# Block of gated FFNs around a convolution and chunked-scan mixer, with norms

A Trainium2 kernel in Tile, and a series of changes to it. Each change is traced through the code, then its result is given.

The kernel works on two halves of 512 tokens and multiplies matrices block-wise with sums and differences of blocks, each operand split into a high and a low float32r part so that `mm3` issues three matmuls and then one `tick()`. `run_tasks` issues loads and weight preparation a fixed number of tasks ahead of the runs, and `later` queues work that falls due after a number of ticks. In the mixer, generators are interleaved: `build` and the scans form the main stream, while `pump` advances `rest` (the gate and short-convolution units) and `late_convs` supplies the remaining convolutions. Intermediate results such as `qkv_dr`, `y_dr` and `h2_dr` pass through DRAM tiles, and `mix_out` adds the two mixer parts onto the residual. Tile derives the semaphores from the reads and writes of each tile in the order in which the code emits them, so a read emitted before its write is not ordered after it.

## The inputs

The reference program's inputs, by name, type and shape:

~~~text
x: float32 [1, 1024, 1024]
ffn1_norm: float32 [1, 1024]
ffn1_w_in: float32 [1, 1024, 5632]
ffn1_w_out: float32 [1, 2816, 1024]
mix_norm: float32 [1, 1024]
w_mix_in: float32 [1, 1024, 3592]
conv_short_w: float32 [1, 3, 512]
conv_out_norm: float32 [1, 512]
gdn_conv_w: float32 [1, 4, 1536]
gdn_A_log: float32 [1, 4]
gdn_dt_bias: float32 [1, 4]
gdn_out_norm: float32 [1, 128]
w_mix_out: float32 [1, 1024, 1024]
ffn2_norm: float32 [1, 1024]
ffn2_w_in: float32 [1, 1024, 5632]
ffn2_w_out: float32 [1, 2816, 1024]
final_norm: float32 [1024]
~~~

## The kernel

This version passes the check below. Parts that the changes do not touch are left out, as marked.

~~~python
from contextlib import ExitStack
import concourse.bass as bass
import concourse.tile as tile
from concourse import mybir
from concourse._compat import with_exitstack
F32 = mybir.dt.float32
F32R = mybir.dt.float32r
AF = mybir.ActivationFunctionType
ALU = mybir.AluOpType
P = 128
D = 1024
T = 1024
KT = D // P
KH = KT // 2
HALF = 512
NH = T // HALF
FF = 2816
NJ = FF // P
NK = NJ // 2
HEADS = 4
C = 128
NCH = T // C
CPH = NCH // NH
EPS = 1e-6
SLOTS = 56
RAWS = 8
WBUFS = 7
TEMPS = 16
AHEAD_PREP, AHEAD_LOAD = 4, 9
BLK = 32
NB = C // BLK
PACE = (2.7, 2.05)
EARLY = 5
C_ID, C_LE, C_GT, C_ONE = 0, 128, 256, 384
C_IND = 512
C_PN = C_IND + 2
C_PP = C_PN + 8
NCONST = C_PP + 8
V_N = {"ffn1": 0, "mix": 8, "ffn2": 16, "final": 24}
V_CS = 32
V_CO = V_CS + 12
V_GC = V_CO + 4
V_AL = V_GC + 48
V_DT = V_AL + 4
V_GN = V_DT + 4
NVEC = V_GN + 1
# ... lines 47 to 65 left out
):
    nc = tc.nc
    PS = bass.MemoryType.PSUM
    const = ctx.enter_context(tc.tile_pool(name="const", bufs=1))
    dram = ctx.enter_context(tc.tile_pool(name="dram", bufs=1, space=bass.MemoryType.DRAM))
    wp = ctx.enter_context(tc.tile_pool(name="wp", bufs=1))
    xp = ctx.enter_context(tc.tile_pool(name="xp", bufs=1))
    def slot(dt, name):
        return xp.tile([P, HALF], dt, name=name, tag="s", bufs=SLOTS)
    def raw_tile(name="raw"):
        return wp.tile([P, HALF], F32, name=name, tag="raw", bufs=RAWS)
    def tt_tile(name):
        return wp.tile([P, HALF], F32, name=name, tag="tt", bufs=4)
# ... lines 79 to 82 left out
    def split(src, alloc, names=("hi", "lo")):
        hi = alloc(F32R, names[0])
        lo = alloc(F32R, names[1])
        tc.keep_in_program_order(nc.scalar.copy(out=hi, in_=src))
        nc.vector.tensor_tensor(out=lo, in0=src, in1=hi.bitcast(F32), op=ALU.subtract)
        return hi, lo
    def wsplit(src):
        return split(src, lambda dt, name: wp.tile([P, HALF], dt, name=name, tag=name, bufs=WBUFS), ("whi", "wlo"))
# ... lines 91 to 93 left out
    def task(run=None, prep=None, load=None):
        tasks.append((load, prep, run))
    def run_tasks(to=None, between=None):
        to = len(tasks) if to is None else to
        while done_to[2] < to:
            stage = 2
            if done_to[1] < min(done_to[2] + AHEAD_PREP + 1, len(tasks)):
                stage = 0 if done_to[0] < min(done_to[1] + AHEAD_LOAD - AHEAD_PREP + 1, len(tasks)) else 1
            f = tasks[done_to[stage]][stage]
            done_to[stage] += 1
            if f is not None:
                f()
            if stage < 2:
                continue
            if between is not None:
                between()
    scope = {}
    def psum(tag="ps"):
        bufs = {"ps": 8, "mm": 4, "aux": 4}[tag]
        return scope["ps"].tile([P, 512], F32, name=f"ps_{tag}", tag=tag, bufs=bufs)
    def temp4(dt, name):
        return scope["temp"](dt, name)
    def temp(dt, name):
        return temp4(dt, name)[:, 3:HALF + 3]
    vs = const.tile([P, NVEC], F32, name="vs")
    nc.scalar.dma_start(out=vs, in_=vec)
    cs = const.tile([P, NCONST], F32, name="cs")
    nc.scalar.dma_start(out=cs, in_=cst)
    early = const.tile([P, 1], F32, name="early")
# ... lines 123 to 131 left out
    def vcol(i):
        return vs[:, i:i + 1]
    def heads(ap):
        return ap.rearrange("p (h i) -> p h i", h=HEADS)
    def over_heads(ap):
        return ap.unsqueeze(1).broadcast_to([ap.shape[0], HEADS, ap.shape[1]])
    def along(ap, n=P):
        return ap.unsqueeze(2).broadcast_to([P, ap.shape[1], n])
    count, queue = [0], []
    def later(n, f):
        queue.append((count[0] + n, f))
    def tick():
        count[0] += 1
        due = [f for n, f in queue if n <= count[0]]
        queue[:] = [e for e in queue if e[0] > count[0]]
        for f in due:
            f()
    def mm3(ps, whi, wlo, xhi, xlo, start, stop):
        nc.tensor.matmul(out=ps, lhsT=whi, rhs=xhi, start=start, stop=False, skip_group_check=True)
        nc.tensor.matmul(out=ps, lhsT=whi, rhs=xlo, start=False, stop=False, skip_group_check=True)
        nc.tensor.matmul(out=ps, lhsT=wlo, rhs=xhi, start=False, stop=stop, skip_group_check=True)
        tick()
    def prod(ps, w, xs, start):
        for k in range(KH):
            ks = slice(k * P, (k + 1) * P)
            mm3(ps, w[0][:, ks], w[1][:, ks], xs[k][0], xs[k][1], start and k == 0, k == KH - 1)
    class Norm:
        def __init__(self, hh, bank="ps"):
            self.hh, self.acc, self.rb, self.bank, self.waiting = hh, None, None, bank, []
        def square(self, d, eng=None):
            sq = temp(F32, "sq") if self.acc is not None else slot(F32, "nacc")
            nc.scalar.activation(out=sq, in_=self.hh[d], func=AF.Square)
            if self.acc is not None:
                (eng or nc.gpsimd).tensor_tensor(out=self.acc, in0=self.acc, in1=sq, op=ALU.add)
            else:
                self.acc = sq
        def factor(self, total):
            ms = const.tile([P, 4], F32, name="ms", tag="ms", bufs=2)
            nc.vector.tensor_scalar(out=ms, in0=total, scalar1=1.0 / D, scalar2=EPS, op0=ALU.mult, op1=ALU.add)
            self.rs = const.tile([P, 4], F32, name="rs", tag="rs", bufs=4)
            nc.gpsimd.tensor_tensor(out=self.rs, in0=ms, in1=pneg[:, 0:4], op=ALU.pow)
        def reduce(self):
            cp = psum(self.bank)
            for b in range(4):
                tc.keep_in_program_order(
                    nc.tensor.matmul(out=cp[:, b:b + 1], lhsT=self.acc[:, b * P:(b + 1) * P], rhs=ones[:, 0:1],
                                     start=True, stop=True))
            self.factor(cp[:, 0:4])
        def by_tokens(self, src):
            tot = const.tile([P, 8], F32, name="tot", tag="tot", bufs=2)
            for i, tile_ in enumerate(src):
                tc.keep_in_program_order(
                    nc.scalar.activation(out=tile_, in_=tile_, func=AF.Square, accum_out=tot[:, i:i + 1]))
            tv = tot.rearrange("p (b i) -> p b i", i=2)
            both = const.tile([P, 4], F32, name="both", tag="both", bufs=2)
            nc.vector.tensor_tensor(out=both, in0=tv[:, :, 0], in1=tv[:, :, 1], op=ALU.add)
            self.factor(both)
        def spread(self, pinned=True):
            self.rb = psum(self.bank)
            for b in range(4):
                ins = nc.tensor.matmul(out=self.rb[:, b * P:(b + 1) * P],
                                       lhsT=self.rs[:, b:b + 1].broadcast_to([P, P]),
                                       rhs=ident, start=True, stop=True)
                tc.keep_in_program_order(ins)
            for f in self.waiting:
                f()
        def after(self, n, m):
            later(n, self.reduce)
            later(n + m, self.spread)
        def then(self, f):
            if self.rb is None:
                self.waiting.append(f)
            else:
                f()
    class Blocks:
        def __init__(self, h, which):
            self.h, self.g = h, V_N[which]
            self.s4 = []
            self.b = {n: [None] * KH for n in ("A11", "A12", "S1", "nS2", "S3", "S4", "A22")}
        def gain(self, d):
            return vcol(self.g + d)
        def norm1(self, rb, d):
            hd_ = self.h[0][d]
            nc.vector.scalar_tensor_tensor(out=hd_, in0=hd_, scalar=self.gain(d), in1=rb,
                                           op0=ALU.mult, op1=ALU.mult)
        def split1(self, d):
            self.b["A11" if d < KH else "A12"][d % KH] = split(self.h[0][d], slot)
        def begin2(self, k):
            h2 = self.h[1]
            tc.keep_in_program_order(
                nc.scalar.activation(out=h2[k], in_=h2[k], func=AF.Copy, scale=self.gain(k)))
            nc.vector.scalar_tensor_tensor(out=h2[k], in0=h2[k + KH], scalar=self.gain(k + KH), in1=h2[k],
                                           op0=ALU.mult, op1=ALU.add)
        def sums(self, part, rb):
            h, b = self.h, self.b
            if part == 0:
                for k in range(KH):
                    s1, s2 = h[1][k], h[0][k]
                    nc.vector.tensor_tensor(out=s1, in0=s1, in1=rb, op=ALU.mult)
                    nc.vector.tensor_tensor(out=s2, in0=s2, in1=s1, op=ALU.subtract)
                    b["S1"][k] = split(s1, slot)
                    b["nS2"][k] = split(s2, slot)
            if part == 1:
                for k in range(KH):
                    a22, s2 = h[1][k + KH], h[0][k]
                    nc.vector.scalar_tensor_tensor(out=a22, in0=a22, scalar=self.gain(k + KH), in1=rb,
                                                   op0=ALU.mult, op1=ALU.mult)
                    s4 = temp(F32, "s4")
                    self.s4.append(s4)
                    pool_tt(s4, h[0][k + KH], s2, ALU.add)
                    nc.vector.tensor_tensor(out=s2, in0=s2, in1=a22, op=ALU.add)
                    b["S3"][k] = split(s2, slot)
            if part == 2:
                for k in range(KH):
                    b["A22"][k] = split(h[1][k + KH], slot)
                for k in range(KH):
                    b["S4"][k] = split(self.s4[k], slot)
    class Pair:
        def __init__(self, x, srcs, first, done):
            self.x, self.srcs, self.first, self.done = x, srcs, first, done
            self.r, self.t, self.w, self.pinned = {}, {}, {}, False
        def get(self, *names):
            for n in names:
                row, col_ = int(n[1]) - 1, int(n[2]) - 1
                self.r[n] = load(self.srcs[col_][:, row * HALF:(row + 1) * HALF])
        def ready(self, n, src=None):
            self.w[n] = wsplit(self.r[n] if src is None else src)
# ... lines 259 to 262 left out
        def run_p1(self):
            self.x_ps = psum()
            prod(self.x_ps, self.w.pop("B11"), self.x.b["A11"], True)
            self.copy_p1()
        def copy_p1(self):
            self.p1 = temp4(F32, "p1")
            ins = nc.scalar.copy(out=self.p1[:, 3:HALF + 3], in_=self.x_ps)
            if self.pinned:
                tc.keep_in_program_order(ins)
        def run_p2(self):
            prod(self.x_ps, self.w.pop("B21"), self.x.b["A12"], False)
            self.done("C11", self.first(self.x_ps))
        def head1(self):
            return self.run_p1, lambda: self.ready("B11"), lambda: self.get("B11")
        def head2(self):
            return self.run_p2, lambda: self.ready("B21"), lambda: self.get("B21")
        def both(self, k):
            if k == 0:
                self.z, self.y = psum(), psum()
            ks = slice(k * P, (k + 1) * P)
            for ps, t, s in ((self.z, "T1", "S1"), (self.y, "T2", "nS2")):
                w = self.w[t]
                mm3(ps, w[0][:, ks], w[1][:, ks], *self.x.b[s][k], k == 0, k == KH - 1)
            if k == KH - 1:
                self.w.pop("T1"), self.w.pop("T2")
                self.u2 = temp4(F32, "u2")
                nc.vector.tensor_tensor(out=self.u2[:, 3:HALF + 3], in0=self.y, in1=self.p1[:, 3:HALF + 3], op=ALU.add)
# ... lines 290 to 324 left out
    def all_pairs(pairs, x, norm2, between={}):
        norm2.then(lambda: x.sums(0, norm2.rb))
        for a in (0, 2):
            products = list(zip(*(p.body() for p in pairs[a:a + 2])))
            if a == 0:
                for one, two in zip(*products[:2]):
                    task(None, one[1], one[2])
                    task(None, two[1])
                for k in range(KH):
                    task(lambda k=k: [p.both(k) for p in pairs[:2]])
            for n, two in enumerate(products):
                if a == 0 and n == 1:
                    task(lambda: norm2.then(lambda: x.sums(2, norm2.rb)),
                         lambda: norm2.then(lambda: x.sums(1, norm2.rb)))
                if a > 0 or n > 1:
                    for t in two:
                        task(*t)
            if a in between:
                task(between[a])
        for i in range(4, len(pairs)):
            body = list(pairs[i].body())
            if EARLY <= i + 1 < len(pairs):
                body[2:2] = [pairs[i + 1].head1()]
                body[4:4] = [pairs[i + 1].head2()]
            for t in body:
                task(*t)
    def gate_pair(x, w_in, j, gs, store):
        t = {}
        def first(ps):
            c = temp4(F32, "c11")
            nc.scalar.activation(out=c[:, 3:HALF + 3], in_=ps, func=AF.Silu)
            return c
        def done(n, tile_):
            t[n] = tile_[:, 3:HALF + 3]
            if n == "C21":
                nc.scalar.activation(out=t[n], in_=t[n], func=AF.Silu)
            other = {"C11": "C12", "C12": "C11", "C21": "C22", "C22": "C21"}[n]
            if other in t:
                hf = 0 if n in ("C11", "C12") else 1
                g = t["C12"] if hf == 0 else t["C22"]
                nc.vector.tensor_tensor(out=g, in0=g, in1=t["C21" if hf else "C11"], op=ALU.mult)
                gs[j, hf] = g
                store(j, hf)
        return Pair(x, (w_in[j, 0], w_in[j, 1]), first, done)
    G_BLOCKS = ("A11", "A12", "A22", "S1", "nS2", "S3", "S4")
    def ffn_in(x, norms, w_in, name, start=None):
        gs = {}
        g_dr = {n: [dram.tile([P, HALF], F32, name=f"{name}{n}{k}") for k in range(NK)] for n in G_BLOCKS}
        def put(n, k, g):
            nc.sync.dma_start(out=g_dr[n][k], in_=g)
        def store(j, hf):
            k = j // 2
            if hf == 0:
                put("A11" if j % 2 == 0 else "A12", k, gs[j, 0])
            elif j % 2:
                put("A22", k, gs[j, 1])
            if j % 2 and (j, 0) in gs and (j, 1) in gs:
                a11, a12, a21, a22 = gs[j - 1, 0], gs[j, 0], gs[j - 1, 1], gs[j, 1]
                s = {}
                def make(n, p, q, op):
                    s[n] = temp(F32, n)
                    pool_tt(s[n], p, q if q is not None else s[{"nS2": "S1", "S4": "nS2"}[n]],
                            op)
                    put(n, k, s[n])
                for i, args in enumerate((("S1", a21, a22, ALU.add), ("nS2", a11, None, ALU.subtract),
                                          ("S3", a11, a21, ALU.subtract), ("S4", a12, None, ALU.add))):
                    later(8 + 5 * i, lambda args=args: make(*args))
        pairs = [gate_pair(x, w_in, j, gs, store) for j in range(NJ)]
        if start is None:
            early_heads(pairs[:EARLY])
        else:
            start(pairs)
        all_pairs(pairs, x, norms[1])
        return g_dr
    def early_heads(pairs):
        for p in pairs:
            task(*p.head1())
        for p in pairs:
            task(*p.head2())
    def ffn_out(acc, fill, g_dr, w_out, t1_done, t2_done, by_tile=False):
        tsum = {}
        rows = {"B11": (0, 0), "B12": (0, 1), "B21": (1, 0), "B22": (1, 1)}
        def get(n, k):
            row, c = rows[n]
            return load(w_out[2 * k + row][:, c * HALF:(c + 1) * HALF])
        def step(banks, a, b, k, start, held=None):
            r, ops = {}, {}
            more = ("B12",) if b in ("B11", "B22") else ()
            def loads():
                r["x"] = load(g_dr[a][k])
                for n in {"T1": (), "T3": (), "nT2": ("B22",), "T4": ("B21",)}.get(b, (b,) + more):
                    r[n] = get(n, k)
# ... lines 417 to 419 left out
            def ready():
                if b == "B11":
                    tsums("T1", r["B12"], r["B11"], ALU.subtract)
                if b == "B22":
                    tsums("T3", r["B22"], r["B12"], ALU.subtract)
                if b == "nT2":
                    tsums("nT2", tsum["T1", k], r["B22"], ALU.subtract)
                if b == "T4":
                    t = tsum[b, k] = tsum.pop(("nT2", k))
                    pool_tt(t, t, r["B21"], ALU.add)
                ops["x"] = split(r["x"], temp, ("ghi", "glo"))
                ops["w"] = wsplit(tsum[b, k] if b[0] != "B" else r[b])
            def run():
                if start and k == 0:
                    banks[:] = [psum() for _ in range(KH)]
                for d in range(KH):
                    one(d, k == NK - 1)
# ... lines 437 to 442 left out
            else:
                held.append(one)
                task(None, ready, loads)
        def product(banks, a, b, start, *to, then=None, after=None, by_tile=False):
            held = []
            for k in range(NK):
# ... lines 449 to 475 left out
    def scoped(stack, name, temps=0):
        scope["sb"] = stack.enter_context(tc.tile_pool(name=name, bufs=1))
        scope["ps"] = stack.enter_context(tc.tile_pool(name=name + "ps", bufs=1, space=PS))
        scope["temp"] = lambda dt, n: scope["sb"].tile([P, HALF + 4], dt, name=n, tag="t", bufs=temps)
# ... lines 480 to 486 left out
    h_dr = [[dram.tile([P, HALF], F32, name=f"h_dr{hf}{d}") for d in range(KT)] for hf in range(NH)]
    with ExitStack() as stack:
# ... lines 489 to 491 left out
        def by_tokens(hf):
            tiles = []
            for b in range(KH):
                for i in range(2):
                    tiles.append(slot(F32, "xtok"))
                    tc.keep_in_program_order(nc.sync.dma_start(out=tiles[-1], in_=xtok[hf, b][:, i, :]))
            return tiles
        def get_x(hf, *ds):
            for d in ds:
                tc.keep_in_program_order(nc.sync.dma_start(out=h[hf][d], in_=xT[hf, d]))
        def first_heads(pairs):
            early = pairs[:EARLY]
            four = early[:4]
            for p in early:
                p.pinned = True
            rows1 = by_tokens(0)
            for k in range(KH):
                get_x(0, k)
                early[k].get("B11")
            get_x(0, *range(KH, KT))
            norms[0].by_tokens(rows1)
            norms[0].spread()
            for p in four:
                p.x_ps = psum()
                p.ready("B11")
            def first(k):
                x.norm1(norms[0].rb, k)
                x.split1(k)
            def run(k):
                for p in four:
                    w, ks = p.w["B11"], slice(k * P, (k + 1) * P)
                    mm3(p.x_ps, w[0][:, ks], w[1][:, ks], *x.b["A11"][k], k == 0, k == KH - 1)
                if k == KH - 1:
                    for p in four:
                        p.w.pop("B11")
                        p.copy_p1()
            for k in range(KH):
                first(k)
            rows2 = []
            def then():
                for d in range(KH, KT):
                    first(d)
                norms[1].by_tokens(rows2)
            def then2():
                for k in range(KH):
                    x.begin2(k)
            for k in range(KH):
                task(lambda k=k: run(k))
            task(*early[4].head1())
            task(*early[0].head2())
            task(None, then, lambda: rows2.extend(by_tokens(1)))
            task(*early[1].head2())
            task(None, None, lambda: get_x(1, 0, 4, 1, 5))
            task(*early[2].head2())
            task(norms[1].spread, then2, lambda: get_x(1, 2, 6, 3, 7))
            task(*early[3].head2())
            task(*early[4].head2())
# ... lines 549 to 569 left out
        rb2 = const.tile([P, HALF], F32, name="rb2")
        nm[1].then(lambda: nc.scalar.copy(out=rb2, in_=nm[1].rb))
        wba = const.tile([P, 12, 8], F32, name="wba")
        nc.sync.dma_start(out=wba[:, 0:KT, :], in_=w_ba)
        nc.vector.tensor_tensor(out=wba[:, KT:12, :], in0=wba[:, KH:KT, :], in1=wba[:, 0:KH, :], op=ALU.subtract)
        wba2 = const.tile([P, 12, 16], F32R, name="wba2")
        nc.scalar.copy(out=wba2[:, :, 0:8], in_=wba)
        nc.vector.tensor_tensor(out=wba2[:, :, 8:16], in0=wba, in1=wba2[:, :, 0:8].bitcast(F32), op=ALU.subtract)
        ba = const.tile([P, NCH, 8], F32, name="ba")
# ... lines 579 to 587 left out
        def finish_ba(hf, bas):
# ... lines 589 to 593 left out
            bl = const.tile([P, CPH, 8], F32, name="bl", tag="bl", bufs=1)
# ... lines 595 to 599 left out
        def small(name, n=NCH * HEADS):
            return const.tile([P, n], F32, name=name, tag=name)
# ... lines 602 to 635 left out
        qkv_dr = [[dram.tile([P, HEADS, HALF], F32, name=f"qkv_dr{g}{hf}") for hf in range(NH)] for g in range(3)]
        v_dr = [dram.tile([P, HALF + 3], F32, name=f"v_dr{n}") for n in range(HEADS)]
        u_dr = [dram.tile([P, HALF + 3], F32, name=f"u_dr{n}") for n in range(12)]
        def conv4(n, hf, u, acc):
            wc = V_GC + 4 * n
            nc.scalar.activation(out=acc, in_=u[:, 3:HALF + 3], func=AF.Copy, scale=vcol(wc + 3))
            for i in range(3):
                nc.vector.scalar_tensor_tensor(out=acc, in0=u[:, i:i + HALF], scalar=vcol(wc + i), in1=acc,
                                               op0=ALU.mult, op1=ALU.add)
            nc.scalar.activation(out=acc, in_=acc, func=AF.Silu)
            nc.sync.dma_start(out=qkv_dr[n // HEADS][hf][:, n % HEADS, :], in_=acc)
        def qkv_pair(n):
            us = {}
            def first(ps):
                u = temp4(F32, "u")
                nc.scalar.copy(out=u[:, 3:HALF + 3], in_=ps)
                return u
            def done(name, tile_):
                us[name] = tile_
                i = int(name[2]) - 1
                t1, t2 = (us.get(f"C{hf}{i + 1}") for hf in (1, 2))
                if t1 is not None and t2 is not None:
                    nc.scalar.copy(out=t2[:, 0:3], in_=t1[:, HALF:HALF + 3])
                    nc.sync.dma_start(out=u_dr[n + i], in_=t2[:, 0:HALF + 3])
                    nc.gpsimd.memset(t1[:, 0:3], 0.0)
                    if n < 2 * HEADS + 2:
                        conv4(n + i, 0, t1, temp(F32, "cv"))
                    else:
                        nc.sync.dma_start(out=v_dr[n + i - 2 * HEADS], in_=t1[:, 0:HALF + 3])
            return Pair(xm, (w_qkv[n], w_qkv[n + 1]), first, done)
        pairs = [qkv_pair(n) for n in (4, 6, 0, 2, 8, 10)]
        early_heads(pairs[:EARLY])
# ... lines 668 to 681 left out
    z_dr = [dram.tile([P, HEADS, HALF], F32, name=f"z_dr{hf}") for hf in range(NH)]
    y_dr = [[[dram.tile([P, 2, HALF], F32, name=f"y_dr{part}{hf}{pr}") for pr in range(2)]
             for hf in range(NH)] for part in range(2)]
    with ExitStack() as stack:
        scoped(stack, "mx")
        mx = scope["sb"]
        def halo(dt, name):
            return mx.tile([P, HALF + 4], dt, name=name, tag="halo", bufs=3)
# ... lines 690 to 699 left out
        def rings(**counts):
            n = 0
            for name, b in counts.items():
                ring[name] = gd_tiles[n:n + b]
                n += b
        def gt_tile(name, bufs=None):
            if name not in ring:
                return mx.tile([P, HEADS * P], F32, name=name, tag=name, bufs=bufs)
            used[name] = used.get(name, -1) + 1
            return ring[name][used[name] % len(ring[name])]
        def col(name, n=HEADS):
            return mx.tile([P, n], F32, name=name, tag=name, bufs=2)
        def per_head(ps, lhs, rhs, start=True, stop=True):
            for t in range(HEADS):
                sl = slice(t * P, (t + 1) * P)
                nc.tensor.matmul(out=ps[:, sl], lhsT=lhs[:, sl], rhs=rhs[:, sl], start=start, stop=stop)
        def flip(src):
            ps = psum("aux")
            for t in range(HEADS):
                sl = slice(t * P, (t + 1) * P)
                nc.tensor.transpose(out=ps[:, sl], in_=src[:, sl], identity=ident)
            return ps
        def cols(a, c):
            return a[:, c * HEADS:(c + 1) * HEADS]
        ghi = mx.tile([P, NCH * HEADS], F32R, name="ghi")
        nc.vector.tensor_copy(out=ghi, in_=gcol)
        glo = mx.tile([P, NCH * HEADS], F32R, name="glo")
        nc.vector.tensor_tensor(out=glo, in0=gcol, in1=ghi.bitcast(F32), op=ALU.subtract)
        mask = mx.tile([P, 2 * P], F32R, name="mask")
# ... lines 729 to 731 left out
        for i in range(2):
            yf = mx.tile([P, HEADS * P], F32, name=f"yf{i}")
            nc.gpsimd.memset(yf, 0.0)
            yfull.append(yf)
            xs = mx.tile([64, HEADS * 64], F32, name=f"x64{i}")
# ... lines 737 to 740 left out
        def small_tile(name, bufs=2):
            return mx.tile([P, HEADS * BLK], F32, name=name, tag=name, bufs=bufs)
# ... lines 743 to 754 left out
        stash = [{n: dram.tile([P, HEADS * P], F32, name=f"st_{n}{c}") for n in ("kg", "qg", "v", "kd", "at", "lt")}
                 for c in range(NCH)]
        diag_l = [dram.tile([CPH, HEADS, P, BLK], F32, name=f"diag_l{g}") for g in range(NH)]
        diag_x = [dram.tile([CPH, HEADS, P, BLK], F32, name=f"diag_x{g}") for g in range(NH)]
        def keep(c, name, tile_):
            nc.sync.dma_start(out=stash[c][name], in_=tile_)
        def build(c):
# ... lines 762 to 775 left out
            for t in range(HEADS):
                junk = mx.tile([P, P], F32, name="junk", tag="junk", bufs=1)
# ... lines 778 to 807 left out
            for r in range(NB):
                nc.scalar.copy(out=hd(dl)[rows(r)], in_=heads(lt)[rows(r), :, rows(r)])
            nc.sync.dma_start(out=diag_l[hf][c % CPH].rearrange("h p j -> p h j"), in_=hd(dl))
            yield
            pq = psum("aux")
            per_head(pq, kT, qT)
            at = dec
            nc.vector.tensor_tensor(out=at, in0=pq, in1=dec, op=ALU.mult)
            nc.gpsimd.affine_select(out=heads(at), in_=heads(at), pattern=[[0, HEADS], [1, C]], base=0,
                                    channel_multiplier=-1, compare_op=ALU.is_ge, fill=0.0)
            keep(c, "at", at)
            yield
            nc.sync.dma_start(out=heads(vT), in_=qkv_dr[2][hf][:, :, ts])
            pq2 = flip(qT)
            for t in range(HEADS):
                junk = mx.tile([P, P], F32, name="junk", tag="junk", bufs=1)
                nc.scalar.activation(out=junk, in_=pq2[:, t * P:(t + 1) * P], func=AF.Square,
                                     accum_out=ssq[:, HEADS + t:HEADS + t + 1])
            nc.vector.tensor_scalar(out=ssq, in0=ssq, scalar1=EPS, scalar2=None, op0=ALU.add)
            nrm = col("nrm", 2 * HEADS)
# ... lines 828 to 832 left out
            yield
            pv2 = flip(vT)
            v = gt_tile("v")
            nc.vector.tensor_tensor(out=heads(v), in0=heads(pv2), in1=along(nrm[:, 0:HEADS]), op=ALU.mult)
# ... lines 837 to 842 left out
        def solve(g):
# ... lines 844 to 851 left out
            for j in range(BLK - 1):
                lrow, xrow = ((t[j // hr][:, j % hr * BLK:(j % hr + 1) * BLK]) for t in (lb, xb))
                for i in range(2):
# ... lines 855 to 858 left out
                    tmp = mx.tile([nb, hr * hr], F32, name="sv", tag="sv", bufs=1)
# ... lines 860 to 870 left out
        def finish(c):
# ... lines 872 to 908 left out
            p64 = mx.tile([P, HEADS * 64], F32, name="p64", tag="p64", bufs=1)
# ... lines 910 to 922 left out
        def scan(c):
# ... lines 924 to 961 left out
            for t in range(HEADS):
                junk = mx.tile([P, P], F32, name="junk", tag="junk", bufs=1)
# ... lines 964 to 981 left out
        def conv_norm(acc, t, hf):
            sq = mx.tile([P, HALF], F32, name="sq", tag="cs", bufs=3)
            nc.scalar.activation(out=sq, in_=acc, func=AF.Square)
            def reduce():
                pc2 = psum("mm")
                for b in range(4):
                    nc.tensor.matmul(out=pc2[:, 2 * b:2 * b + 2], lhsT=sq[:, b * P:(b + 1) * P], rhs=ind2,
                                     start=True, stop=True)
                ms = mx.tile([P, 8], F32, name="cms", tag="cms", bufs=2)
                nc.vector.tensor_scalar(out=ms, in0=pc2[:, 0:8], scalar1=1.0 / 64, scalar2=EPS,
                                        op0=ALU.mult, op1=ALU.add)
                rs = mx.tile([P, 8], F32, name="crs", tag="crs", bufs=2)
                nc.gpsimd.tensor_tensor(out=rs, in0=ms, in1=pneg[:, 0:8], op=ALU.pow)
                later(8, lambda: scale(rs))
            def scale(rs):
                rw = mx.tile([P, HALF], F32, name="rw", tag="cs", bufs=3)
                nc.scalar.copy(out=rw.rearrange("p (e i) -> p e i", i=64), in_=along(rs, 64))
                rb = psum("mm")
                for b in range(4):
                    nc.tensor.matmul(out=rb[:, b * P:(b + 1) * P], lhsT=rw[:, b * P:(b + 1) * P],
                                     rhs=ident, start=True, stop=True)
                nc.vector.scalar_tensor_tensor(out=acc, in0=acc, scalar=vcol(V_CO + t), in1=rb,
                                               op0=ALU.mult, op1=ALU.mult)
                nc.sync.dma_start(out=y_dr[0][hf][t // 2][:, t % 2, :], in_=acc)
            later(7, reduce)
        z_done = []
        def unit_steps(evac):
            w = ahead.pop(0)
            load_unit()
            get_unit()
            for hf in range(NH):
                ps = psum("mm")
                for k in range(KT):
                    wk, ks = w[k // KH], slice(k % KH * P, (k % KH + 1) * P)
                    mm3(ps, wk[0][:, ks], wk[1][:, ks], *xs_all[hf][k], k == 0, k == KT - 1)
                    if k < KT - 1:
                        yield
                evac(hf, ps)
                yield
        def z_steps():
            for t in range(HEADS):
                def evac(hf, ps):
                    s = mx.tile([P, HALF], F32, name="s", tag="cs", bufs=3)
                    nc.scalar.activation(out=s, in_=ps, func=AF.Silu)
                    nc.sync.dma_start(out=z_dr[hf][:, t, :], in_=s)
                yield from unit_steps(evac)
            z_done.append(True)
        def conv_steps():
            for t in range(4):
                ccs, us, accs = [], [], []
                def evac_c(hf, ps):
                    cc = mx.tile([P, HALF], F32, name="cc", tag="cs", bufs=3)
                    nc.scalar.copy(out=cc, in_=ps)
                    ccs.append(cc)
                def evac_h(hf, ps):
                    u = halo(F32, "u")
                    if hf == 0:
                        nc.vector.memset(u[:, 0:2], 0.0)
                    else:
                        nc.vector.tensor_copy(out=u[:, 0:2], in_=us[0][:, HALF:HALF + 2])
                    nc.vector.tensor_tensor(out=u[:, 2:HALF + 2], in0=ps, in1=ccs[hf], op=ALU.mult)
                    us.append(u)
                    wc = V_CS + 3 * t
                    acc = mx.tile([P, HALF], F32, name="acc", tag="acc", bufs=3)
                    nc.scalar.activation(out=acc, in_=u[:, 2:HALF + 2], func=AF.Copy, scale=vcol(wc + 2))
                    for i in range(2):
                        nc.vector.scalar_tensor_tensor(out=acc, in0=u[:, i:i + HALF], scalar=vcol(wc + i), in1=acc,
                                                       op0=ALU.mult, op1=ALU.add)
                    accs.append(acc)
                def evac_b(hf, ps):
                    nc.vector.tensor_tensor(out=accs[hf], in0=ps, in1=accs[hf], op=ALU.mult)
                    conv_norm(accs[hf], t, hf)
                for evac in (evac_c, evac_h, evac_b):
                    yield from unit_steps(evac)
        def others():
            yield from z_steps()
            yield from conv_steps()
        def late_convs():
            first = [(n, 0, v_dr[n - 8]) for n in (10, 11)]
            for n, hf, src in first + [(n, 1, u_dr[n]) for n in (4, 5, 6, 7, 0, 1, 2, 3, 8, 9, 10, 11)]:
                u = halo(F32, "u")
                nc.sync.dma_start(out=u[:, 0:HALF + 3], in_=src)
                yield
                conv4(n, hf, u, mx.tile([P, HALF], F32, name="cv", tag="acc", bufs=3))
                yield
        late = late_convs()
        rest = others()
        owed = [0.0]
        def pump(n):
            owed[0] += n
            while owed[0] >= 1:
                owed[0] -= 1
                if next(rest, rest) is rest:
                    tick()
        def pipeline(gens, lag):
            gens, live = list(gens), []
            while gens or live:
                if gens and (not live or live[-1][1] >= lag):
                    live.append([gens.pop(0), 0])
                for e in list(live):
                    if next(e[0], live) is live:
                        live.remove(e)
                    else:
                        e[1] += 1
                        yield
# ... lines 1087 to 1094 left out
        def drive(main, n_main, side, n_side):
            for _ in main:
                pump(n_main)
                for _ in range(n_side):
                    next(side, None)
        def second_half():
            for _ in pipeline([build(c) for c in (6, 7)], 6):
                pump(PACE[1])
                yield
            solving = solve(1)
            for _ in solving:
                next(solving, None)
                yield
        rings(qT=3, kT=3, vT=3, v=2, dec=3, kd=2, lt=2, eb=2)
        builds = pipeline([build(c) for c in range(CPH)], 3)
        drive(builds, PACE[0], late, 1)
        for _ in late:
            pass
        side = solve(0)
        drive(pipeline([build(c) for c in (4, 5)], 3), PACE[0], side, 3)
        for _ in side:
            pass
        rings(qT=2, kT=1, vT=1, v=1, dec=1, kd=1, lt=1, eb=1, kg=2, qg=2, vs=2, kds=2, at=2, lts=1, zt=1, ot=1)
        side = second_half()
        scans = pipeline([inverse_and_scan(c) for c in range(NCH)], 5)
        while CPH - 1 not in scanned:
            next(scans)
            pump(PACE[1])
            next(side, None)
        h2 = [[None] * KT for _ in range(NH)]
        h2_dr = [[dram.tile([P, HALF], F32, name=f"h2_dr{hf}{d}") for d in range(KT)] for hf in range(NH)]
        x2 = Blocks(h2, "ffn2")
        norms2 = [Norm(h2[0], "mm"), Norm(h2[1])]
        def mix_out(part, hf, last, also=None):
            bank = "mm"
            ys, w = [], {}
            def loads(u):
                if u == 0:
                    ys[:] = [load(y_dr[part][hf][k // 2][:, k % 2, :]) for k in range(4)]
                w[u] = [load(w_mo[part, u][:, i * HALF:(i + 1) * HALF]) for i in range(2)]
            def ready(u):
                if u == 0:
                    ys[:] = [split(y, slot) for y in ys]
                w[u] = [wsplit(r) for r in w[u]]
                if not last:
                    for d in (2 * u, 2 * u + 1):
                        h2[hf][d] = slot(F32, "h2")
                        tc.keep_in_program_order(nc.scalar.dma_start(out=h2[hf][d], in_=h_dr[hf][d]))
            def run(u, dd):
                d = 2 * u + dd
                ps = psum(bank)
                for k in range(4):
                    wk, sl = w[u][k // 2], slice((k % 2 * 2 + dd) * P, (k % 2 * 2 + dd + 1) * P)
                    mm3(ps, wk[0][:, sl], wk[1][:, sl], *ys[k], k == 0, k == 3)
                hn = h2[hf][d]
                nc.vector.tensor_tensor(out=hn, in0=ps, in1=hn, op=ALU.add)
                if last:
                    norms2[hf].square(d, nc.vector if hf else None)
                    nc.sync.dma_start(out=h2_dr[hf][d], in_=hn)
                    if hf == 1 and d >= KH:
                        x2.begin2(d - KH)
            for u in range(4):
                task(lambda u=u: run(u, 0), lambda u=u: ready(u), lambda u=u: loads(u))
                task(lambda u=u: run(u, 1), also and (lambda u=u: also(u)))
        run_tasks()
        def between():
            for _ in range(2):
                next(scans, None)
        n_first = len(tasks)
        task(lambda: [None for _ in rest])
        mix_out(1, 0, False)
        run_tasks(n_first + 5, between)
        mix_out(0, 0, True)
        task(lambda: norms2[0].after(8, 4))
        norms2[0].then(lambda: [x2.norm1(norms2[0].rb, d) for d in range(KT)])
        mix_out(0, 1, False)
        run_tasks(len(tasks), between)
        for _ in scans:
            pass
        while queue:
            tick()
        mix_out(1, 1, True, lambda u: [x2.split1(d) for d in (2 * u, 2 * u + 1)])
        n_mix = len(tasks)
        task(lambda: norms2[1].after(8, 4))
        g_dr = ffn_in(x2, norms2, w2_in, "f2")
        run_tasks(n_mix)
    with ExitStack() as stack:
        scoped(stack, "f2", TEMPS)
        acc, fill = residual(h2_dr)
        last = [Norm(acc[hf]) for hf in range(NH)]
        def pre_scaled(d):
            return d % 3 == 1
        def gain(hf, d):
            a = acc[hf][d]
            nc.scalar.activation(out=a, in_=a, func=AF.Copy, scale=vcol(V_N["final"] + d))
        def scale_out(hf, cut=slice(0, HALF)):
            rb = temp(F32, "rbs")
            nc.scalar.copy(out=rb[:, cut], in_=last[hf].rb[:, cut])
            for d in range(KT):
                a = acc[hf][d][:, cut]
                if pre_scaled(d):
                    nc.gpsimd.tensor_tensor(out=a, in0=a, in1=rb[:, cut], op=ALU.mult)
                else:
                    nc.vector.scalar_tensor_tensor(out=a, in0=a, scalar=vcol(V_N["final"] + d),
                                                   in1=last[hf].rb[:, cut], op0=ALU.mult, op1=ALU.mult)
                (nc.scalar if hf and pre_scaled(d) else nc.sync).dma_start(out=out[hf, d][:, cut], in_=a)
        def out_t1():
            for d in range(KT):
                last[0].square(d)
            last[0].after(14, 4)
            last[0].then(lambda: [gain(0, d) for d in range(KT) if pre_scaled(d)] and scale_out(0))
        def out_t2(d):
            last[1].square(d, nc.vector)
            if pre_scaled(d):
                gain(1, d)
        ffn_out(acc, fill, g_dr, w2_out, out_t1, out_t2, by_tile=True)
        run_tasks()
        sums = psum()
        ms, rs = (const.tile([P, 4], F32, name=n) for n in ("last_ms", "last_rs"))
        for i in range(2):
            two = slice(2 * i, 2 * i + 2)
            for b in range(2 * i, 2 * i + 2):
                nc.tensor.matmul(out=sums[:, b:b + 1], lhsT=last[1].acc[:, b * P:(b + 1) * P], rhs=ones[:, 0:1],
                                 start=True, stop=True)
            nc.vector.tensor_scalar(out=ms[:, two], in0=sums[:, two], scalar1=1.0 / D, scalar2=EPS,
                                    op0=ALU.mult, op1=ALU.add)
            nc.gpsimd.tensor_tensor(out=rs[:, two], in0=ms[:, two], in1=pneg[:, two], op=ALU.pow)
        rbs = [psum() for _ in range(2)]
        for i in range(2):
            for b in range(2 * i, 2 * i + 2):
                nc.tensor.matmul(out=rbs[i][:, b * P:(b + 1) * P], lhsT=rs[:, b:b + 1].broadcast_to([P, P]),
                                 rhs=ident, start=True, stop=True)
            last[1].rb = rbs[i]
            scale_out(1, slice(2 * i * P, (2 * i + 2) * P))
        while queue:
            tick()
def _constants(np):
    a = np.arange(P)
    cols = [np.eye(P), a[:, None] <= a[None, :], a[:, None] > a[None, :], np.ones((P, P))]
# ... lines 1234 to 1237 left out
def kernel(**inputs):
# ... lines 1239 to 1277 left out
    args = [nc.dram_tensor(k, v.shape, mybir.dt.from_np(v.dtype), kind="ExternalInput").ap()
            for k, v in arrays.items()]
    out = nc.dram_tensor("out_0_dram", (NH, KT, P, HALF), F32, kind="ExternalOutput").ap()
# ... lines 1281 to 1286 left out
~~~

## The check

Each version is built for the chip and then run in the instruction-level simulator with its race detector on. The run must end, and the outputs must be finite and agree with the reference within bounds. A version can fail by a data race (a PSUM bank conflict among them), a semaphore race, a deadlock, NaN or inf, wrong values, a read of memory that it has not written, or a refusal by the build. The simulator fills memory that was never written with NaN and refuses most reads of bytes that still belong to an earlier tile. Tile gives a tile its slot at its first write; tiles of one tag take their slots in the order in which the code first writes them, while other ready work may be reordered; a deadlock over slots is found when the kernel is built.

## Change 1, to the kernel above

~~~diff
--- before.py
+++ after.py
@@ -1148,7 +1148,7 @@
                     mm3(ps, wk[0][:, sl], wk[1][:, sl], *ys[k], k == 0, k == 3)
                 hn = h2[hf][d]
                 nc.vector.tensor_tensor(out=hn, in0=ps, in1=hn, op=ALU.add)
-                if last:
+                if part == 1:
                     norms2[hf].square(d, nc.vector if hf else None)
                     nc.sync.dma_start(out=h2_dr[hf][d], in_=hn)
                     if hf == 1 and d >= KH:
@@ -1161,7 +1161,7 @@
             for _ in range(2):
                 next(scans, None)
         n_first = len(tasks)
-        task(lambda: [None for _ in rest])
+        task(lambda: print('LEFT', len([None for _ in rest])))
         mix_out(1, 0, False)
         run_tasks(n_first + 5, between)
         mix_out(0, 0, True)
~~~

The change makes `mix_out` square and store `h2[hf][d]` when `part == 1` instead of when `last` is set, and has the task that drains `rest` print a count. Two things are to be checked: whether `norms2[hf].square` and the `h2_dr[hf][d]` store see `h2[hf][d]` after both parts are added, and whether `rest` is exhausted before `mix_out` loads `y_dr[0]`.

The calls come in the order `mix_out(1, 0, False)`, `mix_out(0, 0, True)`, `mix_out(0, 1, False)`, `mix_out(1, 1, True)`, and each `run` adds one part into `hn = h2[hf][d]` in place. For half 1, part 1 is the second to be added, so `part == 1` picks the same call as `last`. For half 0 it is the first. `norms2[0].square` and the store to `h2_dr[0][d]` are emitted while `hn` holds the residual plus part 1 only. The later add of part 0 waits for those reads and alters neither copy.

The list inside `print` consumes `rest` in task `n_first`. `run_tasks(n_first + 5, between)` then runs four tasks of 4 ticks, 16 against the 7 + 8 that the last `conv_norm` needs, before the tasks of `mix_out(0, 0, True)` exist. This place holds.

So `x2.norm1` scales the full `h2[0]` by a factor taken from partial sums, and `residual(h2_dr)` starts from half-0 rows that lack part 0. Half 0 of the output is wrong.

Verdict: it gives wrong values.

Result: the version gave wrong values.

~~~text
output 0 (1, 1024, 1024): relative error 1.209e-01 (under 2e-2 is asked for); farthest at (0, 431, 190): -1.2487953901290894 for -2.1011080741882324
~~~

## Change 2, to the kernel above

~~~diff
--- before.py
+++ after.py
@@ -29,7 +29,7 @@
 AHEAD_PREP, AHEAD_LOAD = 4, 9
 BLK = 32
 NB = C // BLK
-PACE = (2.7, 2.05)
+PACE = (2.8, 2.2)
 EARLY = 5
 C_ID, C_LE, C_GT, C_ONE = 0, 128, 256, 384
 C_IND = 512
@@ -334,11 +334,12 @@
                     task(lambda k=k: [p.both(k) for p in pairs[:2]])
             for n, two in enumerate(products):
                 if a == 0 and n == 1:
-                    task(lambda: norm2.then(lambda: x.sums(2, norm2.rb)),
-                         lambda: norm2.then(lambda: x.sums(1, norm2.rb)))
+                    task(None, lambda: norm2.then(lambda: x.sums(1, norm2.rb)))
                 if a > 0 or n > 1:
                     for t in two:
                         task(*t)
+                if a == 0 and n == 2:
+                    task(None, lambda: norm2.then(lambda: x.sums(2, norm2.rb)))
             if a in between:
                 task(between[a])
         for i in range(4, len(pairs)):
@@ -658,7 +659,7 @@
                     nc.scalar.copy(out=t2[:, 0:3], in_=t1[:, HALF:HALF + 3])
                     nc.sync.dma_start(out=u_dr[n + i], in_=t2[:, 0:HALF + 3])
                     nc.gpsimd.memset(t1[:, 0:3], 0.0)
-                    if n < 2 * HEADS + 2:
+                    if n < 2 * HEADS:
                         conv4(n + i, 0, t1, temp(F32, "cv"))
                     else:
                         nc.sync.dma_start(out=v_dr[n + i - 2 * HEADS], in_=t1[:, 0:HALF + 3])
@@ -992,7 +993,7 @@
                                         op0=ALU.mult, op1=ALU.add)
                 rs = mx.tile([P, 8], F32, name="crs", tag="crs", bufs=2)
                 nc.gpsimd.tensor_tensor(out=rs, in0=ms, in1=pneg[:, 0:8], op=ALU.pow)
-                later(8, lambda: scale(rs))
+                later(6, lambda: scale(rs))
             def scale(rs):
                 rw = mx.tile([P, HALF], F32, name="rw", tag="cs", bufs=3)
                 nc.scalar.copy(out=rw.rearrange("p (e i) -> p e i", i=64), in_=along(rs, 64))
@@ -1057,7 +1058,7 @@
             yield from z_steps()
             yield from conv_steps()
         def late_convs():
-            first = [(n, 0, v_dr[n - 8]) for n in (10, 11)]
+            first = [(n, 0, v_dr[n - 8]) for n in (8, 9, 10, 11)]
             for n, hf, src in first + [(n, 1, u_dr[n]) for n in (4, 5, 6, 7, 0, 1, 2, 3, 8, 9, 10, 11)]:
                 u = halo(F32, "u")
                 nc.sync.dma_start(out=u[:, 0:HALF + 3], in_=src)
@@ -1107,6 +1108,10 @@
                 yield
         rings(qT=3, kT=3, vT=3, v=2, dec=3, kd=2, lt=2, eb=2)
         builds = pipeline([build(c) for c in range(CPH)], 3)
+        for _ in range(6):
+            next(builds)
+            pump(PACE[0])
+            next(late), next(late)
         drive(builds, PACE[0], late, 1)
         for _ in late:
             pass
@@ -1121,11 +1126,13 @@
             next(scans)
             pump(PACE[1])
             next(side, None)
+        for _ in rest:
+            pass
         h2 = [[None] * KT for _ in range(NH)]
         h2_dr = [[dram.tile([P, HALF], F32, name=f"h2_dr{hf}{d}") for d in range(KT)] for hf in range(NH)]
         x2 = Blocks(h2, "ffn2")
         norms2 = [Norm(h2[0], "mm"), Norm(h2[1])]
-        def mix_out(part, hf, last, also=None):
+        def mix_out(part, hf, also=None):
             bank = "mm"
             ys, w = [], {}
             def loads(u):
@@ -1136,7 +1143,7 @@
                 if u == 0:
                     ys[:] = [split(y, slot) for y in ys]
                 w[u] = [wsplit(r) for r in w[u]]
-                if not last:
+                if part == 0:
                     for d in (2 * u, 2 * u + 1):
                         h2[hf][d] = slot(F32, "h2")
                         tc.keep_in_program_order(nc.scalar.dma_start(out=h2[hf][d], in_=h_dr[hf][d]))
@@ -1148,7 +1155,7 @@
                     mm3(ps, wk[0][:, sl], wk[1][:, sl], *ys[k], k == 0, k == 3)
                 hn = h2[hf][d]
                 nc.vector.tensor_tensor(out=hn, in0=ps, in1=hn, op=ALU.add)
-                if last:
+                if part == 1:
                     norms2[hf].square(d, nc.vector if hf else None)
                     nc.sync.dma_start(out=h2_dr[hf][d], in_=hn)
                     if hf == 1 and d >= KH:
@@ -1157,23 +1164,23 @@
                 task(lambda u=u: run(u, 0), lambda u=u: ready(u), lambda u=u: loads(u))
                 task(lambda u=u: run(u, 1), also and (lambda u=u: also(u)))
         run_tasks()
+        for n in range(6):
+            tick()
+            next(scans)
+        mix_out(0, 0)
+        mix_out(1, 0)
+        task(lambda: norms2[0].after(8, 4))
+        norms2[0].then(lambda: [x2.norm1(norms2[0].rb, d) for d in range(KT)])
+        mix_out(0, 1)
         def between():
             for _ in range(2):
                 next(scans, None)
-        n_first = len(tasks)
-        task(lambda: [None for _ in rest])
-        mix_out(1, 0, False)
-        run_tasks(n_first + 5, between)
-        mix_out(0, 0, True)
-        task(lambda: norms2[0].after(8, 4))
-        norms2[0].then(lambda: [x2.norm1(norms2[0].rb, d) for d in range(KT)])
-        mix_out(0, 1, False)
         run_tasks(len(tasks), between)
         for _ in scans:
             pass
         while queue:
             tick()
-        mix_out(1, 1, True, lambda u: [x2.split1(d) for d in (2 * u, 2 * u + 1)])
+        mix_out(1, 1, lambda u: [x2.split1(d) for d in (2 * u, 2 * u + 1)])
         n_mix = len(tasks)
         task(lambda: norms2[1].after(8, 4))
         g_dr = ffn_in(x2, norms2, w2_in, "f2")
~~~

The change retimes `PACE`, `sums(2)` and `scale`, defers two more first-half convolutions to `late_convs`, drains `rest` earlier, and runs `mix_out` part 0 before part 1. Two things are to be checked: whether every `conv_norm` store to `y_dr[0][hf]` is issued before `mix_out` loads it, and whether `late_convs` writes all of `qkv_dr[2][0]` before `build` reads it into `vT`.

The last unit of `conv_steps` is `evac_b` for `t` = 3. Call the tick of its half-0 `conv_norm` 0: `reduce` is due at 7 and `scale` at 7 + 6 = 13. Half 1 of the unit makes eight `mm3` calls, so `rest` ends at tick 8 or later, and the six `tick()` calls reach 14. The store into `y_dr[0][0][1]` is therefore emitted before `run_tasks` calls `loads(0)` of `mix_out(0, 0)`. The half-1 store is due at 21. `mix_out(0, 1)` starts at the 18th task and is loaded nine tasks ahead, after eight runs of four ticks.

All four V heads now pass through `v_dr[0]` to `v_dr[3]`, and `late_convs` takes them first, two `next(late)` calls each, eight in all. Every warm-up step makes two after its `next(builds)`, so four build steps complete `qkv_dr[2][0]`. The old schedule had two heads at one call per step, likewise four steps, and the build step that loads `vT` has not moved. The load follows the stores, and Tile's read-after-write edge orders them.

Verdict: it passes the check.

Result: the version passed the check.

## Change 3, to the kernel above

~~~diff
--- before.py
+++ after.py
@@ -29,7 +29,7 @@
 AHEAD_PREP, AHEAD_LOAD = 4, 9
 BLK = 32
 NB = C // BLK
-PACE = (2.7, 2.05)
+PACE = (3.0, 2.6)
 EARLY = 5
 C_ID, C_LE, C_GT, C_ONE = 0, 128, 256, 384
 C_IND = 512
@@ -180,8 +180,7 @@
         def by_tokens(self, src):
             tot = const.tile([P, 8], F32, name="tot", tag="tot", bufs=2)
             for i, tile_ in enumerate(src):
-                tc.keep_in_program_order(
-                    nc.scalar.activation(out=tile_, in_=tile_, func=AF.Square, accum_out=tot[:, i:i + 1]))
+                nc.scalar.activation(out=tile_, in_=tile_, func=AF.Square, accum_out=tot[:, i:i + 1])
             tv = tot.rearrange("p (b i) -> p b i", i=2)
             both = const.tile([P, 4], F32, name="both", tag="both", bufs=2)
             nc.vector.tensor_tensor(out=both, in0=tv[:, :, 0], in1=tv[:, :, 1], op=ALU.add)
@@ -218,8 +217,7 @@
             self.b["A11" if d < KH else "A12"][d % KH] = split(self.h[0][d], slot)
         def begin2(self, k):
             h2 = self.h[1]
-            tc.keep_in_program_order(
-                nc.scalar.activation(out=h2[k], in_=h2[k], func=AF.Copy, scale=self.gain(k)))
+            nc.scalar.activation(out=h2[k], in_=h2[k], func=AF.Copy, scale=self.gain(k))
             nc.vector.scalar_tensor_tensor(out=h2[k], in0=h2[k + KH], scalar=self.gain(k + KH), in1=h2[k],
                                            op0=ALU.mult, op1=ALU.add)
         def sums(self, part, rb):
~~~

The change raises `PACE` to (3.0, 2.6) and takes `keep_in_program_order` off the activations in `by_tokens` and `begin2`. Two things are to be checked: whether `conv_steps` and `late_convs`, interleaved at the new rate, always find a free `halo` and `acc` slot, and whether the unpinned activations still run in an order that respects their in-place tiles and frees the `s` slots.

`late_convs` fills one `halo` tile in one step and uses it up in the next, where `conv4` also writes and stores one `acc`-tagged tile. `conv_steps` keeps `us[0]` from `evac_h` of half 0 to `evac_h` of half 1, where the second `u` is made and last read. That is 1 + 2 = 3 `halo` tiles for `bufs=3`. Two `accs` and one `cv` make 3 `acc` tiles for `bufs=3`. The last `scale` of a `t` comes 7 + 8 = 15 ticks after `evac_b`, and the next `evac_h` comes after 16 + 8 = 24. `PACE` enters none of these counts.

Each `by_tokens` activation reads and writes its own `tile_` and one column of `tot`; its only data input is the DMA that filled the tile, so its slot's release waits for no later `s` tile. The vector add reads `tot` behind all eight. In `begin2` the activation and `scalar_tensor_tensor` share `h2[k]`. Tile's read and write edges keep both orders without the pin, and `s` slots are still taken in code order.

Verdict: it passes the check.

Result: the version passed the check.

## Change 4, on top of change 2

~~~diff
--- before.py
+++ after.py
@@ -29,7 +29,7 @@
 AHEAD_PREP, AHEAD_LOAD = 4, 9
 BLK = 32
 NB = C // BLK
-PACE = (2.8, 2.2)
+PACE = (3.0, 2.6)
 EARLY = 5
 C_ID, C_LE, C_GT, C_ONE = 0, 128, 256, 384
 C_IND = 512
@@ -180,8 +180,7 @@
         def by_tokens(self, src):
             tot = const.tile([P, 8], F32, name="tot", tag="tot", bufs=2)
             for i, tile_ in enumerate(src):
-                tc.keep_in_program_order(
-                    nc.scalar.activation(out=tile_, in_=tile_, func=AF.Square, accum_out=tot[:, i:i + 1]))
+                nc.scalar.activation(out=tile_, in_=tile_, func=AF.Square, accum_out=tot[:, i:i + 1])
             tv = tot.rearrange("p (b i) -> p b i", i=2)
             both = const.tile([P, 4], F32, name="both", tag="both", bufs=2)
             nc.vector.tensor_tensor(out=both, in0=tv[:, :, 0], in1=tv[:, :, 1], op=ALU.add)
@@ -266,9 +265,7 @@
             self.copy_p1()
         def copy_p1(self):
             self.p1 = temp4(F32, "p1")
-            ins = nc.scalar.copy(out=self.p1[:, 3:HALF + 3], in_=self.x_ps)
-            if self.pinned:
-                tc.keep_in_program_order(ins)
+            nc.scalar.copy(out=self.p1[:, 3:HALF + 3], in_=self.x_ps)
         def run_p2(self):
             prod(self.x_ps, self.w.pop("B21"), self.x.b["A12"], False)
             self.done("C11", self.first(self.x_ps))
@@ -503,8 +500,6 @@
         def first_heads(pairs):
             early = pairs[:EARLY]
             four = early[:4]
-            for p in early:
-                p.pinned = True
             rows1 = by_tokens(0)
             for k in range(KH):
                 get_x(0, k)
@@ -1126,8 +1121,10 @@
             next(scans)
             pump(PACE[1])
             next(side, None)
+        LEFT=[0]
         for _ in rest:
-            pass
+            LEFT[0] += 1
+        print('LEFT',LEFT)
         h2 = [[None] * KT for _ in range(NH)]
         h2_dr = [[dram.tile([P, HALF], F32, name=f"h2_dr{hf}{d}") for d in range(KT)] for hf in range(NH)]
         x2 = Blocks(h2, "ffn2")
@@ -1216,6 +1213,7 @@
                 gain(1, d)
         ffn_out(acc, fill, g_dr, w2_out, out_t1, out_t2, by_tile=True)
         run_tasks()
+        last[1].rb = psum()
         sums = psum()
         ms, rs = (const.tile([P, 4], F32, name=n) for n in ("last_ms", "last_rs"))
         for i in range(2):
@@ -1226,12 +1224,10 @@
             nc.vector.tensor_scalar(out=ms[:, two], in0=sums[:, two], scalar1=1.0 / D, scalar2=EPS,
                                     op0=ALU.mult, op1=ALU.add)
             nc.gpsimd.tensor_tensor(out=rs[:, two], in0=ms[:, two], in1=pneg[:, two], op=ALU.pow)
-        rbs = [psum() for _ in range(2)]
         for i in range(2):
             for b in range(2 * i, 2 * i + 2):
-                nc.tensor.matmul(out=rbs[i][:, b * P:(b + 1) * P], lhsT=rs[:, b:b + 1].broadcast_to([P, P]),
+                nc.tensor.matmul(out=last[1].rb[:, b * P:(b + 1) * P], lhsT=rs[:, b:b + 1].broadcast_to([P, P]),
                                  rhs=ident, start=True, stop=True)
-            last[1].rb = rbs[i]
             scale_out(1, slice(2 * i * P, (2 * i + 2) * P))
         while queue:
             tick()
~~~

The change raises `PACE`, unpins the activations in `by_tokens` and `copy_p1`, counts the leftover steps of `rest`, and puts the final broadcast in one PSUM tile instead of two. Two things are to be checked: whether the second pair of matmuls into `last[1].rb` leaves what `scale_out` reads intact, and whether `copy_p1` reads `x_ps` before `run_p2` accumulates into it.

The matmuls of `i` = 0 write columns 0 to 255 of `last[1].rb` and `scale_out` reads that cut; those of `i` = 1 write columns 256 to 511 of the same bank with `start=True`. The Trainium skill, on the page "PSUM — Partial Sum Buffer", says that such a matmul clears the bank's `has_written` bits and leaves the data. Every group here is one matmul, so no later accumulation meets a cleared bit, and the first 256 columns keep their bytes. Tile also serializes accesses of two engines to one bank of a tensor, so the second pair does not collide with the scalar and vector reads of the first cut. The second `scale_out` reads only its own columns.

`run_p1` emits `prod(..., True)` and then `copy_p1`; `run_p2` later emits matmuls into the same `self.x_ps`. The copy has a read-after-write edge on the first product, and the matmuls of `run_p2` have a write-after-read edge on the copy. The pin only placed the copy among unrelated scalar work. The read leaves the bits set, so `run_p2` still accumulates.

Verdict: it passes the check.

Result: the version passed the check.

## Change 5, on top of change 4

~~~diff
--- before.py
+++ after.py
@@ -29,7 +29,7 @@
 AHEAD_PREP, AHEAD_LOAD = 4, 9
 BLK = 32
 NB = C // BLK
-PACE = (3.0, 2.6)
+PACE = (2.7, 2.05)
 EARLY = 5
 C_ID, C_LE, C_GT, C_ONE = 0, 128, 256, 384
 C_IND = 512
@@ -180,7 +180,8 @@
         def by_tokens(self, src):
             tot = const.tile([P, 8], F32, name="tot", tag="tot", bufs=2)
             for i, tile_ in enumerate(src):
-                nc.scalar.activation(out=tile_, in_=tile_, func=AF.Square, accum_out=tot[:, i:i + 1])
+                tc.keep_in_program_order(
+                    nc.scalar.activation(out=tile_, in_=tile_, func=AF.Square, accum_out=tot[:, i:i + 1]))
             tv = tot.rearrange("p (b i) -> p b i", i=2)
             both = const.tile([P, 4], F32, name="both", tag="both", bufs=2)
             nc.vector.tensor_tensor(out=both, in0=tv[:, :, 0], in1=tv[:, :, 1], op=ALU.add)
@@ -217,8 +218,7 @@
             self.b["A11" if d < KH else "A12"][d % KH] = split(self.h[0][d], slot)
         def begin2(self, k):
             h2 = self.h[1]
-            tc.keep_in_program_order(
-                nc.scalar.activation(out=h2[k], in_=h2[k], func=AF.Copy, scale=self.gain(k)))
+            nc.scalar.activation(out=h2[k], in_=h2[k], func=AF.Copy, scale=self.gain(k))
             nc.vector.scalar_tensor_tensor(out=h2[k], in0=h2[k + KH], scalar=self.gain(k + KH), in1=h2[k],
                                            op0=ALU.mult, op1=ALU.add)
         def sums(self, part, rb):
@@ -248,7 +248,7 @@
     class Pair:
         def __init__(self, x, srcs, first, done):
             self.x, self.srcs, self.first, self.done = x, srcs, first, done
-            self.r, self.t, self.w, self.pinned = {}, {}, {}, False
+            self.r, self.t, self.w = {}, {}, {}
         def get(self, *names):
             for n in names:
                 row, col_ = int(n[1]) - 1, int(n[2]) - 1
~~~

The change sets `PACE` to (2.7, 2.05), pins the activations in `by_tokens`, unpins the one in `begin2`, and removes the `pinned` attribute of `Pair`. Two things are to be checked: whether all `conv_norm` stores to `y_dr[0][0]` are issued before `mix_out(0, 0)` loads them at this pace, and whether `begin2` stays correctly ordered around its in-place update of `h2[k]`.

`pump` decides how many steps of `rest` are issued among the builds and scans, and ticks once `rest` is spent; the `LEFT` loop issues whatever remains. In the last unit, `evac_b` of `t` = 3, the half-0 `conv_norm` queues `reduce` 7 ticks on, and `reduce` queues `scale` 6 ticks further, 13 in all. The half-1 matmuls of the same unit supply 8 ticks and the loop `for n in range(6)` supplies 6, so 14 ticks have passed before `run_tasks` reaches `loads(0)` of `mix_out(0, 0)`. The stores for smaller `t` belong to earlier units and are due sooner. Neither entry of `PACE` appears in this sum.

`begin2(d - KH)` is called after `square(d)` and the `h2_dr` store of `d`; the tile `h2[k]`, with `k` = `d - KH`, was squared and stored four runs earlier. The activation rewrites `h2[k]`, so Tile makes it wait for both readers, the DMA's completion included. `scalar_tensor_tensor` then reads `h2[k]` and waits for the activation. Those edges come from the tile accesses and remain without the pin.

Verdict: it passes the check.

Result: the version passed the check.

## Change 6, on top of change 2

~~~diff
--- before.py
+++ after.py
@@ -29,7 +29,7 @@
 AHEAD_PREP, AHEAD_LOAD = 4, 9
 BLK = 32
 NB = C // BLK
-PACE = (2.8, 2.2)
+PACE = (2.7, 2.1)
 EARLY = 5
 C_ID, C_LE, C_GT, C_ONE = 0, 128, 256, 384
 C_IND = 512
@@ -334,12 +334,11 @@
                     task(lambda k=k: [p.both(k) for p in pairs[:2]])
             for n, two in enumerate(products):
                 if a == 0 and n == 1:
-                    task(None, lambda: norm2.then(lambda: x.sums(1, norm2.rb)))
+                    task(lambda: norm2.then(lambda: x.sums(2, norm2.rb)),
+                         lambda: norm2.then(lambda: x.sums(1, norm2.rb)))
                 if a > 0 or n > 1:
                     for t in two:
                         task(*t)
-                if a == 0 and n == 2:
-                    task(None, lambda: norm2.then(lambda: x.sums(2, norm2.rb)))
             if a in between:
                 task(between[a])
         for i in range(4, len(pairs)):
@@ -659,7 +658,7 @@
                     nc.scalar.copy(out=t2[:, 0:3], in_=t1[:, HALF:HALF + 3])
                     nc.sync.dma_start(out=u_dr[n + i], in_=t2[:, 0:HALF + 3])
                     nc.gpsimd.memset(t1[:, 0:3], 0.0)
-                    if n < 2 * HEADS:
+                    if n < 2 * HEADS + 2:
                         conv4(n + i, 0, t1, temp(F32, "cv"))
                     else:
                         nc.sync.dma_start(out=v_dr[n + i - 2 * HEADS], in_=t1[:, 0:HALF + 3])
@@ -993,7 +992,7 @@
                                         op0=ALU.mult, op1=ALU.add)
                 rs = mx.tile([P, 8], F32, name="crs", tag="crs", bufs=2)
                 nc.gpsimd.tensor_tensor(out=rs, in0=ms, in1=pneg[:, 0:8], op=ALU.pow)
-                later(6, lambda: scale(rs))
+                later(8, lambda: scale(rs))
             def scale(rs):
                 rw = mx.tile([P, HALF], F32, name="rw", tag="cs", bufs=3)
                 nc.scalar.copy(out=rw.rearrange("p (e i) -> p e i", i=64), in_=along(rs, 64))
@@ -1058,7 +1057,7 @@
             yield from z_steps()
             yield from conv_steps()
         def late_convs():
-            first = [(n, 0, v_dr[n - 8]) for n in (8, 9, 10, 11)]
+            first = [(n, 0, v_dr[n - 8]) for n in (10, 11)]
             for n, hf, src in first + [(n, 1, u_dr[n]) for n in (4, 5, 6, 7, 0, 1, 2, 3, 8, 9, 10, 11)]:
                 u = halo(F32, "u")
                 nc.sync.dma_start(out=u[:, 0:HALF + 3], in_=src)
@@ -1108,10 +1107,6 @@
                 yield
         rings(qT=3, kT=3, vT=3, v=2, dec=3, kd=2, lt=2, eb=2)
         builds = pipeline([build(c) for c in range(CPH)], 3)
-        for _ in range(6):
-            next(builds)
-            pump(PACE[0])
-            next(late), next(late)
         drive(builds, PACE[0], late, 1)
         for _ in late:
             pass
@@ -1126,8 +1121,10 @@
             next(scans)
             pump(PACE[1])
             next(side, None)
+        LEFT=[0]
         for _ in rest:
-            pass
+            LEFT[0]+=1
+        print('LEFT',LEFT)
         h2 = [[None] * KT for _ in range(NH)]
         h2_dr = [[dram.tile([P, HALF], F32, name=f"h2_dr{hf}{d}") for d in range(KT)] for hf in range(NH)]
         x2 = Blocks(h2, "ffn2")
~~~

The change sets `PACE` to (2.7, 2.1), the `scale` delay to 8 and `sums(2)` as a run step, convolves `n` = 8 and 9 early, removes the six-step warm-up, and counts leftover `rest` steps. Two things are to be checked: whether `late_convs` completes `qkv_dr[2][0]` before `build` reads it, and whether every `y_dr[0][0]` store is issued before `mix_out(0, 0)` loads it.

With `n < 2 * HEADS + 2`, `qkv_pair(8)` convolves heads 8 and 9 itself, and `late_convs` starts with 10 and 11: four `next(side, None)` calls, one per build step under `drive(builds, PACE[0], late, 1)`. In the version it starts from, eight calls at two per step also took four steps, so `qkv_dr[2][0]` is complete at the same build step.

`pump` stops on a condition of the scans, `CPH - 1` in `scanned`, and the `LEFT` loop issues what remains of the 256 steps of `rest`; while some remain, `pump` adds no tick after them. Its last unit is `evac_b` for `t` = 3. Count from the half-0 `conv_norm`: `reduce` is due at 7 and `scale` at 7 + 8 = 15. The half-1 matmuls bring 8 ticks and `for n in range(6)` brings 6, which makes 14.

`run_tasks` starts with loads, so `loads(0)` of `mix_out(0, 0)` is emitted before a 15th tick. For `k` = 3 it reads `y_dr[0][0][1][:, 1, :]`, which the pending `scale` alone was to store. The DMA has no earlier write to wait for, and it reads never-written memory, NaN, for `ys`.

Verdict: it produces NaN or inf.

Result: the version produced NaN or inf.

~~~text
NonfiniteError: y_dr001_7254 has 65536 nan elements, 100%
~~~
